# A change to a kernel

A Trainium2 kernel in Tile. Each change is traced through the code before it is run; then its result is given, and at the end why.

## The inputs

From the reference program:

~~~python
D_MODEL = 1024
BATCH = 1
SEQ = 512
DEPTH = 2
N_MIXERS = 2
SB_HEADS = 16
SB_HEAD_DIM = D_MODEL // SB_HEADS
Q_BLOCK = 128
D_RNN = (D_MODEL * 5) // 4
LRU_BLOCKS = 10
LRU_BLOCK_W = D_RNN // LRU_BLOCKS
CONV_W = 4
LRU_C = 8.0
D_FF = ((8 * D_MODEL // 3 + 127) // 128) * 128
N_SUB = 3
MACARON_W = 0.5
EPS = 1e-6
N_SB_LAYERS = (DEPTH + 1) // 2
N_LRU_LAYERS = DEPTH // 2
HEAD_DIM = 64
ROPE_THETA = 10000.0
RMS_EPS = 1e-6
N_BRANCH = 3
A_HEADS = 6
A_WIDTH = A_HEADS * HEAD_DIM
A_BLOCK = 256
A_TOPK = 3
A_QCHUNK = 32
B_HEADS = 6
B_WIDTH = B_HEADS * HEAD_DIM
B_KV_DIM = HEAD_DIM
B_TOPK = 256
B_IDX_HEADS = 4
B_IDX_DIM = HEAD_DIM
B_QCHUNK = 128
C_GROUPS = ((128, 1), (512, 4), (2048, 16))
C_SLOTS = 4
C_HEADS = C_SLOTS * len(C_GROUPS)
C_WIDTH = C_SLOTS * HEAD_DIM
C_BLOCK = 128
IN_WIDTH = sum(IN_SPLITS)
IN_OFFSETS = tuple(int(o) for o in np.cumsum(IN_SPLITS)[:-1])
_drawn_inputs = setup_inputs
def setup_inputs(seed=0):
    out = dict(first_inputs(seed))
    for name, value in second_inputs(seed + 1).items():
        if name != "x":
            out[name + "_2"] = value
    return out
def setup_inputs(seed=0):
    import zlib
    import numpy as np
    out = dict(_drawn_inputs(seed))
    spreads = {}
    factors = {'lru_b_r': 5.628, 'norm_g_2': 5.272, 'final_norm_g_2': 2.808}
    for name, (base, spread) in spreads.items():
        noise = np.random.default_rng([zlib.crc32(name.encode()), seed]).standard_normal(out[name].shape)
        drawn = base * np.exp(spread * noise) if base else spread * noise
        out[name] = jnp.asarray(drawn.astype(out[name].dtype))
    for name, factor in factors.items():
        out[name] = (out[name] * factor).astype(out[name].dtype)
    return out
~~~

## The kernel

This version passes the check below. Parts that the changes do not touch are left out, as marked.

~~~python
import contextlib
import heapq
import numpy as np
import concourse.bass as bass
from concourse import mybir
import concourse._compat as _compat
def _warn_once_fixed(msg, *args, **kwargs):
    pass
_compat.warn_once_per_call_stack = _warn_once_fixed
_compat.log.warn_once_per_call_stack = _warn_once_fixed
try:
    bass.log.warn_once_per_call_stack = _warn_once_fixed
except Exception:
    pass
F32 = mybir.dt.float32
F32R = mybir.dt.float32r
I32 = mybir.dt.int32
AF = mybir.ActivationFunctionType
OP = mybir.AluOpType
S = 512
D = 1024
KD = 8
DFF = 2816
KF = 22
DR = 1280
KR = 10
HD = 64
NEG = -1.0e30
FILL = -3.0e38
PICK = -3.3e38
O_AQ, O_AK, O_AV, O_AG = 0, 384, 768, 1152
O_BQ, O_BK, O_BV, O_BG = 1536, 1920, 1984, 2048
O_IQ, O_IK, O_IW = 2432, 2688, 2752
O_CQ, O_CK, O_CV, O_CG, O_MG = 2756, 3524, 4292, 5060, 5316
ROPE = np.concatenate([np.r_[16 * q:16 * q + 16, 32 + 16 * q:48 + 16 * q] for q in range(2)])
def span(a, n=128):
    return np.arange(a, a + n)
def ropecols(*starts):
    return np.concatenate([s + ROPE for s in starts])
def _each(br, *names):
    return [f"{n}{br}{m}" for m in range(KD) for n in names]
HYBRID_ORDER = (
# ... lines 43 to 45 left out
PAIRS = "A0 A1 A2 C00 C01 C10 C11 B0 C20 C21 B1 B2".split()
FIRST = {(0, 0): 6, (0, 1): 4, (1, 0): 4, (1, 1): 4}
STICK_ORDER = "v0 qk2 qk3 qk4 qk5 v1 qk6 qk7".split()
STICK_PARTS = range(0, 6), range(6, 8)
START = "c0 w0 c1 w1 c2 c3 w2 c4 w3 c5 c6 w4 m0 c7 w5 m1 m2 w6 m3 m4 w7 m5 m6 m7"
def segments():
    segs = []
    def ffn(l, i, mods):
        gu = [("ffn_w_gu", (l, i), span(128 * f + (DFF if u else 0))) for f in range(KF) for u in (0, 1)]
        n = FIRST[l, i]
        jobs = [("first", gu[:n], KD)]
        jobs += [(f"gu{j}", [gu[j]], KD) for j in range(n, 2 * KF)]
        jobs += [(f"dn{m}", [("ffn_w_down", (l, i), span(128 * m))], KF) for m in range(KD)]
        segs.append((f"ffn{l}{i}", jobs, mods))
    def mod(l, s, j, a, b):
        return ((l, s, j), a, b)
    ffn(0, 0, [mod(0, 0, 2, 0.16, 0.28), mod(0, 1, 1, 0.28, 0.40), mod(0, 1, 0, 0.40, 0.52), mod(0, 1, 2, 0.52, 0.64),
               mod(0, 2, 1, 0.68, 0.78), mod(0, 2, 0, 0.78, 0.88), mod(0, 2, 2, 0.88, 0.98)])
    def q(p):
        return ("sb_w_qkv", (0,), span(128 * p))
    def k(p):
        return ("sb_w_qkv", (0,), span(D + 128 * p))
# ... lines 68 to 74 left out
    for part, pairs in enumerate(STICK_PARTS):
# ... lines 76 to 80 left out
    def xb(n):
        return ("lru_w_in", (0,), span(DR + 128 * n))
# ... lines 83 to 98 left out
        def w(cols):
            return ("w_in_2", (l,), cols)
# ... lines 101 to 127 left out
LATE = {"ffn00": (0, 0), "sb": (0, 1), "ffn01": (0, 2), "ffn10": (1, 0), "lru": (1, 1), "ffn11": (1, 2)}
# ... lines 129 to 131 left out
    for name, jobs, _ in segs:
# ... lines 133 to 141 left out
def rows_of(job):
    return range(job[2]) if isinstance(job[2], int) else job[2]
# ... lines 144 to 200 left out
VECS = {}
# ... lines 202 to 206 left out
NVEC = _n
def pack_vecs(a):
    cols = [a["mod_b"].reshape(-1), a["norm_g"].reshape(-1), a["final_norm_g"].reshape(-1),
            a["norm_g_2"].reshape(-1), a["final_norm_g_2"].reshape(-1), a["lru_conv_w"].reshape(-1),
            a["lru_conv_b"].reshape(-1), a["lru_b_r"].reshape(-1), a["lru_b_i"].reshape(-1), a["lru_lambda"].reshape(-1)]
    return np.ascontiguousarray(np.concatenate(cols).reshape(NVEC, 128).T)
def constants():
# ... lines 214 to 226 left out
    sub = np.where((j % 4 == p % 4) & (j <= p), 0.0, NEG).astype(np.float32)
    stick = np.where(j >= p, 1.0, 0.0).astype(np.float32)
    sel = np.zeros((128, 256), np.float32)
    for s in range(4):
        for r in (s, 32 + s):
            sel[r, (s // 2) * 128 + (s % 2) * 64:(s // 2) * 128 + (s % 2) * 64 + 64] = 1.0
    return {
        "k_ident": ident,
        "k_rope": np.concatenate([rc, rs], 1),
        "k_mask": np.concatenate([zero, causal, prev, causal, sub, sel], 1),
        "k_stick": np.concatenate([zero, stick], 1),
    }
class Gen:
    def __init__(self, it):
        self.it = it
        self.done = False
class Kern:
    NSLOT = 74
    RAW = 4
    AHEAD = 4
    KEEP = 8
    PAIRS_IN = 5
    CHAIN = 3.4, 3.0, 1.0
    PACE = {"S": 3.2, "A": 5.0, "B": 8.0, "C0": 7.0, "C1": 6.5, "C2": 6.5}
    BANKS = {"mm": 4, "z": 2, "T": 1, "o": 1}
    def __init__(self, tc, io, upto=None):
        self.tc, self.nc, self.io = tc, tc.nc, io
        self.upto = upto
        self.vt = 0.0
        self.heap = []
        self.seq = 0
        self.uid = 0
        self.live = dict.fromkeys(self.BANKS, 0)
        self.lines = {t: [] for t in self.BANKS}
    def spawn(self, it, delay=0.0):
        g = Gen(it)
        if delay <= 0:
            self.step(g)
        else:
            self.seq += 1
            heapq.heappush(self.heap, (self.vt + delay, self.seq, g))
        return g
    def step(self, g):
        try:
            d = next(g.it)
        except StopIteration:
            g.done = True
            return
        self.seq += 1
        heapq.heappush(self.heap, (self.vt + d, self.seq, g))
    def pump(self):
        while self.heap and self.heap[0][0] <= self.vt:
            _, _, g = heapq.heappop(self.heap)
            self.step(g)
    def drain(self, cond=lambda: False):
        while self.heap and not cond():
            self.vt = max(self.vt, self.heap[0][0])
            _, _, g = heapq.heappop(self.heap)
            self.step(g)
    def need(self, cond):
        self.pump()
        if not cond():
            self.drain(cond)
        assert cond()
    def name(self, base):
        self.uid += 1
        return f"{base}_{self.uid}"
    def t(self, base="t", cols=512, dt=F32):
        return self.arena.tile([128, cols], dt, name=self.name(base), tag="t", bufs=self.NSLOT)
    def wide(self):
        return self.arena.tile([128, 1664], F32R, name=self.name("wide"), tag="wide", bufs=4)
    def tiny(self, base="s", cols=16, dt=F32):
        return self.small.tile([128, cols], dt, name=self.name(base), tag="s", bufs=40)
    def bank(self, tag):
        self.need(lambda: self.live[tag] < self.BANKS[tag])
        self.live[tag] += 1
        return self.psum.tile([128, 512], F32, name=self.name(tag), tag=tag, bufs=self.BANKS[tag])
    def get(self, tag):
        me = object()
        line = self.lines[tag]
        line.append(me)
        while line[0] is not me or self.live[tag] >= self.BANKS[tag]:
            yield 0.2
        line.pop(0)
        return self.bank(tag)
    def rel(self, tag, n=1):
        self.live[tag] -= n
    def mm(self, out, lhsT, rhs, start, stop, cost=None):
        if cost is None:
            n = 1
            for x in rhs.shape[1:]:
                n *= x
            cost = max(0.119, n * 0.00042)
            if lhsT.dtype == F32:
                cost = max(0.23, n * 0.00168)
        self.nc.tensor.matmul(out, lhsT, rhs, start=start, stop=stop, skip_group_check=True)
        self.vt += cost
    def transpose(self, out, in_):
        self.nc.tensor.transpose(out, in_, self.ident[:in_.shape[0], :in_.shape[0]])
        self.vt += 0.119
    def split(self, src, base="h", engine=None):
        h = self.t(base + "H", dt=F32R)
        self.nc.scalar.copy(h, src)
        l = self.t(base + "L", dt=F32R)
        (engine or self.nc.vector).tensor_tensor(l, src, h.bitcast(F32), OP.subtract)
        return h, l
    def stream_init(self, entries):
# ... lines 334 to 349 left out
    def stream_dma(self):
        nc = self.nc
        while self.e_dma < len(self.entries):
# ... lines 353 to 359 left out
            elif self.in_ring < self.RAW:
                raw = self.wpool.tile([128, 1024], F32, name=self.name("raw"), tag="raw", bufs=self.RAW)
# ... lines 362 to 373 left out
    def stream_step(self):
# ... lines 375 to 378 left out
        if e[0] == "mod":
            vec, m = e[1], e[2]
            if vec not in self.mods:
                self.mods[vec] = self.modp.tile([128, 8], F32, name=self.name("mod"), tag="mod", bufs=12)
# ... lines 383 to 386 left out
        else:
            j = self.w_conv % 2
            w = raw[j] if type(raw) is list else raw[:, 512 * j:512 * j + 512]
            h = self.wpool.tile([128, 512], F32R, name=self.name("wh"), tag="wh", bufs=self.AHEAD + 1)
            l = self.wpool.tile([128, 512], F32R, name=self.name("wl"), tag="wl", bufs=self.AHEAD + 1)
# ... lines 392 to 435 left out
    def shift_cols(self, at, n):
        cols = self.bank("T")
        for j in range(n):
            w = self.wshift[at, j // 4][:, 128 * (j % 4):128 * (j % 4) + 128]
            self.mm(cols[:, j:j + 1], w, self.ones[:, 0:1], j == 0, True)
        for j in range(0, n, 4):
            self.wshift.pop((at, j // 4))
        late = self.tiny("late", n)
        self.nc.scalar.copy(late, cols[:, 0:n])
        self.rel("T")
        return [late[:, j:j + 1] for j in range(n)]
    def ahead(self, c):
        while self.w_conv < c + 1 + self.look and self.e_conv < len(self.entries):
            self.stream_step()
    def take(self, n):
        c, o = divmod(self.slot, 4)
        self.ahead(c)
        self.parts.pop(c - 1, None)
        self.slot += n
        h, l = self.parts[c]
        return h[:, 128 * o:128 * (o + n)], l[:, 128 * o:128 * (o + n)]
    def job(self, name):
        j = self.jobs.pop(0)
        assert j[0] == name, (j[0], name)
        return j
# ... lines 461 to 488 left out
    def mod_end(self, vec, m, n):
        l, s, j = vec
        nc = self.nc
        out = self.mods[vec][:, m:m + n]
        nc.vector.tensor_tensor(out, out, self.vec("mod_b", 8 * (9 * l + 3 * s + j) + m, n), OP.add)
        if j == 1:
            nc.vector.scalar_tensor_tensor(out, out, 1.0, self.vec("norm_g", 8 * (3 * l + s) + m, n), OP.add, OP.mult)
        elif j == 2:
            nc.vector.tensor_scalar(out, out, 1.0, 1.0 if s == 1 else 0.5, OP.add, OP.mult)
    def mod_of(self, vec):
        assert (vec, KD - 1) in self.full, vec
        return self.mods[vec]
    def vec(self, name, a=0, n=None):
        o, w = VECS[name]
        return self.vecs[:, o + a:o + a + (w - a if n is None else n)]
# ... lines 504 to 517 left out
    def colsum(self, ps, col, tile, first):
        for b in range(4):
            self.mm(ps[:, col + b:col + b + 1], tile[:, 128 * b:128 * b + 128], self.ones[:, 0:1], first and b == 0, True)
    def rsqrt(self, v):
        nc = self.nc
        i = self.tiny("ri", 4, I32)
        nc.vector.tensor_scalar(i, v.bitcast(I32), 1, None, OP.logical_shift_right)
        y = self.tiny("ry", 4)
        nc.vector.tensor_scalar(y.bitcast(I32), i, -1.0, float(0x5F3759DF), OP.mult, OP.add)
        t = self.tiny("rt", 4)
        for _ in range(3):
            nc.vector.tensor_tensor(t, y, y, OP.mult)
            nc.vector.scalar_tensor_tensor(t, t, -0.5, v, OP.mult, OP.mult)
            nc.vector.scalar_tensor_tensor(y, t, 1.5, y, OP.add, OP.mult)
        return y
    def spread(self, y, tag):
        d = self.t("diag")
        for b in range(4):
            self.nc.vector.tensor_scalar(d[:, 128 * b:128 * b + 128], self.ident, y[:, b:b + 1], None, OP.mult)
        ps = self.bank(tag)
        return d, ps
    def spread_mm(self, d, ps):
        for b in range(4):
            self.mm(ps[:, 128 * b:128 * b + 128], self.ones, d[:, 128 * b:128 * b + 128], b == 0, True)
    def mean_eps(self, st):
        v = self.tiny("v", 4)
        self.nc.vector.tensor_scalar(v, st, 1.0 / D, 1e-6, OP.mult, OP.add)
        return v
# ... lines 546 to 565 left out
    def last_norm(self):
        nc = self.nc
        st, (y,) = self.stats()
        self.rel("z")
        d, bc = self.spread(y, "o")
        self.spread_mm(d, bc)
        g = self.vec("final_norm_g_2")
        for m in range(KD):
            o = self.t("out")
            nc.vector.scalar_tensor_tensor(o, self.x[m], g[:, m:m + 1], bc, OP.mult, OP.mult)
            nc.sync.dma_start(self.io["out"][m], o)
        self.rel("o")
    def h_high(self, kt, gs, shift, bc):
        nc = self.nc
        t = self.t("ht")
        nc.vector.scalar_tensor_tensor(t, self.x[kt], gs[:, kt:kt + 1], bc, OP.mult, OP.mult)
        h = self.t("hH", dt=F32R)
        l = self.t("hL", dt=F32R)
        s = shift[:, kt:kt + 1]
        nc.scalar.activation(h, t, AF.Identity, bias=s)
        self.h.append((h, l))
        return lambda: nc.vector.scalar_tensor_tensor(l, t, s, h.bitcast(F32), OP.add, OP.subtract)
# ... lines 588 to 598 left out
        def scale(m):
            while m < KD and ((0, 0, 1), m) not in self.full:
                self.stream_step()
# ... lines 602 to 672 left out
    def h_of(self, kt):
        self.need(lambda: len(self.h) > min(kt + 1, KD - 1))
        return self.h[kt]
    def whole(self, m):
# ... lines 677 to 684 left out
        if self.save:
            d = self.dram.tile([128, 512], F32, name=self.name("xd"), tag="xd", bufs=2 * KD)
# ... lines 687 to 734 left out
    def hmov(self, kt):
        return self.h[kt]
# ... lines 737 to 800 left out
        def mov(kt):
            self.need(lambda: kt in act)
            return act[kt]
# ... lines 804 to 813 left out
    def stack(self, top, low, base):
        out = []
        for e in range(2):
            t = self.t(base, dt=F32R)
            for part, src in enumerate((top, low)):
                self.nc.sync.dma_start(t[64 * part:64 * part + 64, :].bitcast(F32), src[64 * e:64 * e + 64, :].bitcast(F32))
            out.append(t)
        return out
    def stack_q(self, h, l):
        return self.stack(h, l, "qs")
    def stack_k(self, h, l):
        return list(zip(self.stack(h, h, "ks"), self.stack(l, l, "kl")))
    def score(self, z, q, k, qs, ks, first):
        self.mm(z, q[:, qs], k[0][:, ks], first, False)
        self.mm(z, q[:, qs], k[1][:, ks], False, True)
    def join(self, out, ps, e, view=lambda ap: (ap, ap)):
        nc = self.nc
        tmp = self.t("jt")
        a, b = 64 * e, 64 - 64 * e
        nc.scalar.copy(tmp[a:a + 64, :], ps[b:b + 64, :])
        yield 0.8
        nc.vector.tensor_tensor(out(a), tmp[a:a + 64, :], ps[a:a + 64, :], OP.add)
        self.rel("o")
        yield 0.8
    def evac_t(self, ps, moves):
        nc = self.nc
        def dst(t, o, n, step):
            if n == 1 or step == 1:
                return t[:, 128 * o:128 * (o + n)]
            v = t[:, 128 * o:128 * (o + step * (n - 1) + 1)]
            ap = [list(q) for q in v.ap]
            return bass.AP(tensor=v.tensor, offset=v.offset, ap=[ap[0], [128 * step, n], [1, 128]])
        def src(c, n, step):
            v = ps[:, c:c + 128 * n]
            return v if n == 1 or step == 1 else v.rearrange("p (n k) -> p n k", n=n)
        for c, n, pt, o, step in moves:
            nc.scalar.copy(dst(pt[0], o, n, step), src(c, n, step))
        yield 1.0
        for c, n, pt, o, step in moves:
            nc.vector.tensor_tensor(dst(pt[1], o, n, step), src(c, n, step), dst(pt[0], o, n, step).bitcast(F32), OP.subtract)
        self.rel("T")
    def pack_pair(self, e, o):
        return [[(e, 0), (e, 2)], [(e, 3)], [(e, 1), (o, 1)], [(o, 0), (o, 2)], [(o, 3)]]
    def causal_evac(self, ps, pack):
        moves = []
        c = 0
        for head, b in pack:
            if head not in self.pt:
                self.pt[head] = [self.wide(), self.wide()]
                self.left[head] = 4
            moves.append((c, b + 1, self.pt[head], b, 3))
            c += 128 * (b + 1)
        return self.evac_t(ps, moves)
    def causal_pv(self, head, v):
        ps = yield from self.get("o")
        pt = self.pt.pop(head)
        for kt in range(4):
            for part in range(2):
                self.mm(ps[:, 128 * kt:512], v(kt), pt[part][:, 512 * kt:512 * kt + 512 - 128 * kt], kt == 0 and part == 0, True)
        return ps
    def stick(self):
        nc = self.nc
        mask = self.t("stick")
        nc.sync.dma_start(mask, self.io["k_stick"])
        V = {}
        def v_evac(group, ps):
            for b in range(4):
                for j in range(2):
                    vt = self.t("v", dt=F32R)
                    v4 = vt.rearrange("p (h a d) -> p h a d", h=4, a=2)
                    src = ps[b][:, 256 * j:256 * j + 256].rearrange("p (h d) -> p h d", h=4)
                    nc.scalar.copy(v4[:, :, 0, :], src)
                    yield 0.4
                    nc.vector.tensor_tensor(v4[:, :, 1, :], src, v4[:, :, 0, :].bitcast(F32), OP.subtract)
                    V[2 * group + j, b] = vt
                    yield 0.4
                self.rel("mm")
        def stat(kt, b):
            return self.h[kt][0][:, 128 * b:128 * b + 128], self.h[kt][1][:, 128 * b:128 * b + 128]
        heads, O, outs, halves = {}, {}, {}, []
        self.pt, self.left = {}, {}
        queue = []
        def parts(src, late, tag):
            h = self.t("qkH", dt=F32R)
            l = self.t("qkL", dt=F32R)
            if late is None:
                nc.scalar.copy(h, src)
                yield 0.7
# ... lines 902 to 912 left out
        def qk_evac(p, qp, kp, late=(None, None), tag="mm"):
            qh, ql = yield from parts(qp, late[0], tag)
            kh, kl = yield from parts(kp, late[1], tag)
            qs = self.stack_q(qh, ql)
            yield 0.8
            ks = self.stack_k(kh, kl)
            yield 4.0
            for e in range(2):
                heads[2 * p + e] = (qs[e], ks[e])
            for pk in self.pack_pair(2 * p, 2 * p + 1):
                queue.append(pk)
        def unit(pk):
            z = yield from self.get("z")
            c = 0
            segs = []
            for head, b in pk:
                w = 128 * (b + 1)
                self.score(z[:, c:c + w], *heads[head], slice(128 * b, 128 * b + 128), slice(0, w), c == 0)
                segs.append((head, b, c, w))
                c += w
            keep = self.t("keep")
            nc.scalar.activation(keep, z, AF.Sigmoid, scale=-0.125)
            beta = self.t("beta")
            nc.scalar.activation(beta, z, AF.Sigmoid, scale=0.125)
            self.rel("z")
            yield 1.5
            R = self.t("R")
            for head, b, c, w in segs:
                dg = beta[:, c + w - 128:c + w]
                nc.gpsimd.affine_select(dg, dg, [[-1, 128]], OP.is_gt, 0.0, base=0, channel_multiplier=1)
                nc.vector.tensor_tensor_scan(R[:, c:c + w][:, ::-1], keep[:, c:c + w][:, ::-1],
                                             mask[:, 512 - w:512][:, ::-1], 1.0, op0=OP.mult, op1=OP.max)
            yield 2.1
            for head, b, c, w in segs:
                nc.vector.tensor_tensor(beta[:, c:c + w - 1], beta[:, c:c + w - 1], R[:, c + 1:c + w], OP.mult)
            yield 1.5
            T = yield from self.get("T")
            for i in range(4):
                self.transpose(T[:, 128 * i:128 * i + 128], beta[:, 128 * i:128 * i + 128])
            yield from self.causal_evac(T, pk)
            yield 1.0
            for head, b, c, w in segs:
                self.left[head] -= 1
                if self.left[head] == 0:
                    self.spawn(pv(head))
        def pv(head):
            e = head % 2
            while (head // 4, 3) not in V:
                yield 0.5
            ps = yield from self.causal_pv(head, lambda kt: V[head // 4, kt][:, 128 * (head % 4):128 * (head % 4) + 128])
            if head // 2 not in outs:
                outs[head // 2] = self.t("osum")
            out = outs[head // 2]
            yield 0.1
            yield from self.join(lambda a: out[a:a + 64, :], ps, e)
            halves.append(head // 2)
            if halves.count(head // 2) == 2:
                O[head // 2] = out
        def driver():
            while len(O) < 8:
                if queue:
                    self.spawn(unit(queue.pop(0)))
                    yield self.PACE["S"]
                else:
                    yield 0.5
# ... lines 978 to 982 left out
        for name in STICK_ORDER:
            n = int(name[-1])
            if name[0] == "v":
                banks = [self.bank("mm") for _ in range(4)]
                self.proj_tok(name, stat, [(b, True) for b in banks])
                self.spawn(v_evac(n, banks))
# ... lines 989 to 994 left out
        def mov(kt):
            self.need(lambda: kt in O)
            if kt not in split:
                split[kt] = self.split(O[kt], "o")
            return split[kt]
        self.quick = True
        self.gain = self.mod_of((0, 2, 1))
        for part in range(len(STICK_PARTS)):
# ... lines 1003 to 1012 left out
    def lru_consts(self):
        nc = self.nc
        lam = self.vec("lam")
        t = [self.const.tile([128, KR], F32, name=f"lru{i}") for i in range(6)]
        nc.scalar.activation(t[0], lam, AF.Abs)
        nc.scalar.activation(t[0], t[0], AF.Exp, scale=-1.0)
        nc.scalar.activation(t[0], t[0], AF.Ln, bias=1.0)
        nc.vector.tensor_scalar(t[1], lam, -1.0, 0.0, OP.mult, OP.max)
        nc.vector.tensor_tensor(t[1], t[1], t[0], OP.add)
        nc.vector.tensor_scalar(t[2], t[1], 0.5 * 8.0, None, OP.mult)
        nc.vector.tensor_scalar(t[3], t[2], -1.0, None, OP.mult)
        nc.vector.tensor_scalar(t[4], self.vec("b_r"), 0.5, None, OP.mult)
        nc.vector.tensor_scalar(t[5], self.vec("b_i"), 0.5, None, OP.mult)
        self.sp4, self.nsp4, self.hbr, self.hbi = t[2:]
# ... lines 1027 to 1074 left out
        def beta(n):
            nc.scalar.activation(om[n], om[n], AF.Sqrt)
            yield 1.0
            nc.vector.scalar_tensor_tensor(ix[n], ix[n], 0.5, om[n], OP.mult, OP.mult)
            nc.vector.tensor_tensor_scan(om[n], a_.pop(n), ix[n], 0.0, op0=OP.mult, op1=OP.add)
        def out(n, ps, tag="mm"):
            ge = self.t("ge")
            nc.scalar.activation(ge, ps, AF.Gelu_apprx_tanh)
            self.rel(tag)
            yield 0.8
            nc.vector.tensor_tensor(ge, ge, om.pop(n), OP.mult)
            ix.pop(n)
            yield 0.8
            h = self.t("yH", dt=F32R)
            nc.scalar.copy(h, ge)
            yield 0.8
            l = self.t("yL", dt=F32R)
            nc.vector.tensor_tensor(l, ge, h.bitcast(F32), OP.subtract)
            y[n] = (h, l)
        def second():
            self.need(lambda: len(om) == KR)
            bs = [self.spawn(beta(n)) for n in range(KR)]
            self.need(lambda: all(b.done for b in bs))
# ... lines 1098 to 1130 left out
                def mov(kt):
                    self.need(lambda: kt in y)
                    return y[kt]
# ... lines 1134 to 1138 left out
    def hybrid_consts(self):
        nc = self.nc
        self.causal, m = (self.t("hc", w) for w in (512, 384))
        self.sel = self.t("sel", 256, F32R)
        nc.sync.dma_start(self.causal, self.io["k_mask"][:, 0:512])
        nc.sync.dma_start(m, self.io["k_mask"][:, 512:896])
        sel = self.t("sel", 256)
        nc.sync.dma_start(sel, self.io["k_mask"][:, 896:1152])
        nc.scalar.copy(self.sel, sel)
        self.band, self.sub = m[:, 0:256], m[:, 256:384]
    def rope(self, ps, view=None):
# ... lines 1150 to 1160 left out
        l = self.t("rL", dt=F32R)
        src, hv, lv = (r, h, l) if view is None else (view[0](r), view[1](h), view[1](l))
        nc.scalar.copy(hv, src)
        yield 0.8
        nc.vector.tensor_tensor(lv, src, hv.bitcast(F32), OP.subtract)
        return h, l
    DILATED = (lambda t: t.rearrange("p (i r) -> p r i", r=4), lambda t: t.rearrange("p (r i) -> p r i", r=4))
    VIEWS = (None, DILATED, DILATED)
    def softmax(self, pk, key, mask, store=None, normal=True):
        nc = self.nc
        z = (yield from self.get("z"))
        T = self.t("T")
        n = len(pk)
        mx, sm = self.tiny("mx"), self.tiny("sm")
        segs = []
        c = 0
        for i, (head, b, ks) in enumerate(pk):
            w = ks.stop - ks.start
            q, k = key(head)
            self.score(z[:, c:c + w], q, k, slice(128 * b, 128 * b + 128), ks, i == 0)
            at = (mx[:, i:i + 1], sm[:, i:i + 1]) if store is None else store(head, b)
            segs.append((c, w, at))
            nc.vector.tensor_tensor_reduce(T[:, c:c + w], z[:, c:c + w], mask(head, b, w), 1.0, -3.0e38, OP.add, OP.max,
                                           accum_out=at[0])
            c += w
        self.rel("z")
        nm = self.tiny("nm")
        if store is None:
            nc.vector.tensor_scalar(nm[:, 0:n], mx[:, 0:n], -0.125, None, OP.mult)
        else:
            for i, (_, _, at) in enumerate(segs):
                nc.vector.tensor_scalar(nm[:, i:i + 1], at[0], -0.125, None, OP.mult)
        yield 1.3
        for i, (c, w, at) in enumerate(segs):
            nc.scalar.activation(T[:, c:c + w], T[:, c:c + w], AF.Exp, scale=0.125, bias=nm[:, i:i + 1], accum_out=at[1])
        yield 1.3
        if normal:
            rec = self.tiny("rec")
            nc.vector.reciprocal(rec[:, 0:n], sm[:, 0:n])
            for i, (c, w, at) in enumerate(segs):
                nc.scalar.mul(T[:, c:c + w], T[:, c:c + w], rec[:, i:i + 1])
            yield 0.9
        ps = (yield from self.get("T"))
        for i in range(0, segs[-1][0] + segs[-1][1], 128):
            self.transpose(ps[:, i:i + 128], T[:, i:i + 128])
        return ps
    def hybrid(self, l):
        nc = self.nc
        self.h, self.hnext, self.x = self.hnext, [], None
# ... lines 1210 to 1215 left out
        nc.sync.dma_start(self.rc, self.io["k_rope"][:, 0:512])
        nc.sync.dma_start(self.rs, self.io["k_rope"][:, 512:1024])
        q_, k_, outs, gsil, Y, merged = {}, {}, {}, {}, {}, {}
        waiting, queue = list(PAIRS), []
        iq, ik, iw, V, amask = {}, {}, {}, {}, {}
        done = {"A": 0, "B": 0, "C": 0}
        stat_m, stat_l = self.t("stat", 384), self.t("stat", 384)
        nc.gpsimd.memset(stat_m, 0.0)
        nc.gpsimd.memset(stat_l, 0.0)
        sm4 = stat_m.rearrange("p (b c) -> p b c", b=4)
        sl4 = stat_l.rearrange("p (b c) -> p b c", b=4)
        def stat(kt, b):
            return self.h[kt][0][:, 128 * b:128 * b + 128], self.h[kt][1][:, 128 * b:128 * b + 128]
        def stat_dilated(kt, b):
            return tuple(t.rearrange("p (i r) -> p r i", r=4)[:, b, :] for t in self.h[kt])
        def factors():
# ... lines 1232 to 1248 left out
            yd = self.dram.tile([4, 128], F32, name=self.name("yd"), tag="yd", bufs=2)
            y2 = self.iwp.tile([128, 12], F32, name=self.name("y2"), tag="y2", bufs=2)
# ... lines 1251 to 1255 left out
        def idx_evac(ps):
            kh, kl = yield from self.rope(ps[0])
            bk, ikk = self.stack_k(kh, kl)
            k_["B"] = bk
            ik[0] = ikk
            for j in (1, 2):
                h, lo = yield from self.rope(ps[j])
                a, b = self.stack_q(h, lo)
                iq[2 * j - 2], iq[2 * j - 1] = a, b
            yield 5.0
            iq["ready"] = True
        def v_evac(ps, tags, heads, key):
            for b in range(4):
# ... lines 1269 to 1280 left out
                if key == "AB":
                    iw[b] = self.iwp.tile([128, 4], F32, name=self.name("iw"), tag="iw", bufs=8)
# ... lines 1283 to 1286 left out
        def pair_evac(kind, j, qp, kp, view=None):
            qh, ql = yield from self.rope(qp, view)
            if kp is not None:
                kh, kl = yield from self.rope(kp, view)
            while waiting[0] != f"{kind}{j}":
                yield 1.0
            qs = self.stack_q(qh, ql)
# ... lines 1294 to 1297 left out
            yield 7.0
            waiting.pop(0)
            for e in range(2):
                q_[kind, 2 * j + e] = qs[e]
# ... lines 1302 to 1313 left out
        def choose():
            for b in (1, 2, 3):
                w = 128 * (b + 1)
                acc = self.t("pick")
                for i in range(4):
                    z = yield from self.get("z")
                    self.score(z[:, 0:w], iq[i], ik[0], slice(128 * b, 128 * b + 128), slice(0, w), True)
                    r = self.t("relu")
# ... lines 1322 to 1341 left out
        def keyed(hd):
            return q_[hd], k_[hd]
        def causal_mask(hd, b, w):
            if hd[0] == "B" and b:
                return amask[b][:, 0:w]
            return self.causal[:, 512 - w:512]
        def causal_unit(pk):
            ps = yield from self.softmax([(hd, b, slice(0, 128 * (b + 1))) for hd, b in pk], keyed, causal_mask)
            yield from self.causal_evac(ps, pk)
            yield 1.0
            for hd, b in pk:
                self.left[hd] -= 1
                if self.left[hd] == 0:
                    self.spawn(causal_out(hd))
        def causal_out(hd):
            kind, n = hd
            i = n if kind == "A" else 6
            ps = yield from self.causal_pv(hd, lambda kt: V["AB", kt][i // 4][:, 128 * (i % 4):128 * (i % 4) + 128])
            q_.pop(hd)
            k_.pop(hd)
            j = n // 2
            if n % 2 == 0:
                outs[kind, j] = self.t("o")
            o = outs[kind, j]
            yield 0.1
            yield from self.join(lambda a: o[a:a + 64, :], ps, n % 2)
            if n % 2:
                done[kind] += 1
                self.spawn(arrive(kind, j))
        def c_mask(hd, b, w):
            if hd[0] == "C2":
                return self.sub
            if w == 256:
                return self.band
            return self.causal[:, 384:512]
        def c_store(hd, b):
            c = 32 * int(hd[0][1]) + hd[1]
            return sm4[:, b, c:c + 1], sl4[:, b, c:c + 1]
        def c_keys(hd, b):
            if hd[0] == "C0" and b:
                return slice(128 * b - 128, 128 * b + 128)
            return slice(128 * b, 128 * b + 128)
        def c_unit(pk):
            ps = yield from self.softmax([(hd, b, c_keys(hd, b)) for hd, b in pk], keyed, c_mask, c_store, False)
            hd, b0 = pk[0]
            near = hd[0] == "C0"
            if hd not in self.pt:
                self.pt[hd] = [self.wide(), self.wide()]
                self.left[hd] = 2 if near else 1
            pt = self.pt[hd]
            moves = ([(0, 3, pt, 0, 1)] if b0 == 0 else [(0, 4, pt, 3, 1)]) if near else [(0, 4, pt, 0, 1)]
            yield from self.evac_t(ps, moves)
            yield 1.0
            self.left[hd] -= 1
            if self.left[hd] == 0:
                self.spawn(c_out(hd))
        def c_out(hd):
            kind, n = hd
            pt = self.pt.pop(hd)
            ps = yield from self.get("o")
            v = [V["C1" if kind == "C2" else kind, kt][kind == "C2"][:, 128 * n:128 * n + 128] for kt in range(4)]
            for kt in range(4):
                for part in range(2):
                    if kind == "C0":
                        w = 256 if kt < 3 else 128
                        src = pt[part][:, 256 * kt:256 * kt + w]
                        self.mm(ps[:, 128 * kt:128 * kt + w], v[kt], src, kt == 0 and part == 0, True)
                    else:
                        self.mm(ps[:, 128 * kt:128 * kt + 128], v[kt], pt[part][:, 128 * kt:128 * kt + 128], kt == 0 and part == 0, True)
            q_.pop(hd)
            k_.pop(hd)
            j = n // 2
            if n % 2 == 0:
                outs[kind, j] = self.t("oc")
            o = outs[kind, j]
            yield 0.1
            g = int(kind[1])
            tmp = self.t("jt")
            a, b = 64 * (n % 2), 64 - 64 * (n % 2)
            nc.scalar.copy(tmp[a:a + 64, :], ps[b:b + 64, :])
            yield 0.8
            view = self.VIEWS[g]
            dst, s0, s1 = o[a:a + 64, :], tmp[a:a + 64, :], ps[a:a + 64, :]
            if view is not None:
                dst, s0, s1 = view[0](dst), view[1](s0), view[1](s1)
            nc.vector.tensor_tensor(dst, s0, s1, OP.add)
            self.rel("o")
            yield 0.5
            if n % 2:
                done["C"] += 1
                if done["C"] == 6:
                    self.spawn(mixture())
        def mixture():
            row = {}
# ... lines 1436 to 1438 left out
            for which, st in (("m", sm4), ("l", sl4)):
                ps = yield from self.get("T")
                for b in range(4):
                    self.transpose(ps[0:96, 128 * b:128 * b + 128], st[:, b, :])
                for g in range(3):
                    row[which, g] = r = self.t("row")
                    dst, src = r[0:4, :], ps[32 * g:32 * g + 4, :]
                    view = self.VIEWS[g]
                    if view is not None:
                        dst, src = view[0](dst), view[1](src)
                    nc.scalar.copy(dst, src)
# ... lines 1450 to 1452 left out
            R = slice(0, 4)
# ... lines 1454 to 1466 left out
                nc.vector.tensor_tensor(row["m", g][R], row["m", g][R], top[R], OP.mult)
                nc.scalar.copy(wt[g][R], row["m", g][R])
                yield 0.8
                nc.vector.tensor_tensor(wt[g][32:36], row["m", g][R], wt[g][R].bitcast(F32), OP.subtract)
            yield 0.8
            for j in range(2):
                y = outs["C", j] = self.t("o")
                for g in range(3):
                    ps = yield from self.get("o")
                    self.mm(ps, self.sel[:, 128 * j:128 * j + 128], wt[g], True, True)
                    o = outs.pop((f"C{g}", j))
                    yield 0.3
                    if g == 0:
                        nc.vector.tensor_tensor(y, o, ps, OP.mult)
                        self.rel("o")
                    else:
                        nc.vector.tensor_tensor(o, o, ps, OP.mult)
                        self.rel("o")
                        nc.gpsimd.tensor_tensor(y, y, o, OP.add)
                    yield 1.0
                yield from arrive("C", j)
        def gate_evac(kind, j, ps):
            g = self.t("g")
            nc.vector.tensor_tensor(g, ps, inv["row"], OP.mult)
            self.rel("mm")
            yield 0.8
            th = self.t("th")
            nc.scalar.activation(th, g, AF.Tanh, scale=0.5)
            yield 0.8
            nc.vector.scalar_tensor_tensor(th, th, 1.0, g, OP.add, OP.mult)
            gsil[kind, j] = th
            yield from arrive(kind, j)
        def arrive(kind, j):
            if (kind, j) in gsil and (kind, j) in outs:
                o, g = outs.pop((kind, j)), gsil.pop((kind, j))
                nc.vector.scalar_tensor_tensor(o, o, 0.5, g, OP.mult, OP.mult)
                yield 0.8
                h = self.t("yH", dt=F32R)
                nc.scalar.copy(h, o)
                yield 0.8
                lo = self.t("yL", dt=F32R)
                nc.vector.tensor_tensor(lo, o, h.bitcast(F32), OP.subtract)
                Y[kind, j] = (h, lo)
        def ready(kind):
            if kind == "B" and len(amask) < 3:
                return False
            return ("AB" if kind in "AB" else "C0" if kind == "C0" else "C1", 3) in V
        def driver():
            while True:
                if queue and ready(queue[0][1][0][0][0]):
                    f, pk = queue.pop(0)
                    self.spawn(f(pk))
                    yield self.PACE[pk[0][0][0]]
                else:
                    if not waiting and not queue:
                        return
                    yield 0.5
# ... lines 1524 to 1526 left out
        tags = ["mm", "z", "z", "T"]
        banks = [self.bank(t) for t in tags]
        self.proj_tok("vab", stat, [(b, True) for b in banks])
        self.spawn(v_evac(banks, tags, 7, "AB"))
# ... lines 1531 to 1535 left out
        def finished():
            return sum(done.values())
        def reload():
            self.xd = xd
            self.load_x()
            if "x" in inv:
                g = self.vec("final_norm_g")
                for m in range(KD):
                    nc.vector.scalar_tensor_tensor(self.x[m], self.x[m], g[:, m:m + 1], inv["x"], OP.mult, OP.mult)
            if l == 0:
                self.gain = self.vec("norm_g_2", 8, 8)
        def mg_evac(br, m, ps):
            th = self.t("sig")
            nc.vector.tensor_tensor(th, ps, inv["row"], OP.mult)
            self.rel("mm")
            yield 0.8
            nc.scalar.activation(th, th, AF.Tanh, scale=0.5)
            sig[br, m] = th
# ... lines 1554 to 1572 left out
        BR = (("A", 3), ("B", 3), ("C", 2))
# ... lines 1574 to 1607 left out
        def mov(kt):
            self.need(lambda: type(merged[kt]) is tuple)
            return merged[kt]
# ... lines 1611 to 1619 left out
    def load_x(self):
        self.x = []
        for m in range(KD):
            x = self.t("x")
            self.nc.sync.dma_start(x, self.xd[m])
            self.x.append(x)
        self.xd = []
    def run(self):
        tc, nc = self.tc, self.nc
        with contextlib.ExitStack() as es:
            ent = es.enter_context
            self.const = ent(tc.tile_pool(name="const", bufs=1))
            self.modp = ent(tc.tile_pool(name="modp", bufs=1))
            self.small = ent(tc.tile_pool(name="small", bufs=1))
            self.iwp = ent(tc.tile_pool(name="iwp", bufs=1))
            self.wpool = ent(tc.tile_pool(name="wpool", bufs=1))
            self.arena = ent(tc.tile_pool(name="arena", bufs=1))
            self.psum = ent(tc.tile_pool(name="psum", bufs=1, space=bass.MemoryType.PSUM))
            self.dram = ent(tc.tile_pool(name="dram", bufs=1, space=bass.MemoryType.DRAM))
            self.body()
    def body(self):
# ... lines 1641 to 1650 left out
        self.vecs = self.const.tile([128, NVEC], F32, name="vecs")
        self.ident = self.const.tile([128, 128], F32, name="ident")
        self.ones = self.const.tile([128, 128], F32, name="ones")
        self.cact = self.const.tile([128, 1024], F32, name="cact")
        def shown(name):
            if self.upto == name:
                for m in range(KD):
                    nc.sync.dma_start(self.io["out"][m], self.x[m])
                return True
        for l in range(2):
            for i in range(2):
                self.jobs = self.segs[f"ffn{l}{i}"]
                if (l, i) == (1, 1):
                    self.twice = self.save = True
                    self.fgain = self.modp.tile([128, 8], F32, name="gain")
                    nc.vector.tensor_tensor(self.fgain, self.vec("final_norm_g"), self.vec("norm_g_2", 0, 8), OP.mult)
                self.ffn(l, i)
                if shown(f"ffn{l}{i}"):
                    return
                if i:
                    continue
                if l == 0:
                    self.jobs = self.segs["sb"]
                    self.stick()
                else:
                    with self.tc.manual_schedule():
                        self.lru_consts()
                    self.jobs = self.segs["lru"]
                    self.lru()
                if shown("sb" if l == 0 else "lru"):
                    return
        self.hybrid_consts()
        for l in range(2):
            self.jobs = self.segs[f"hy{l}"]
            self.hybrid(l)
            if shown(f"hy{l}"):
                return
        self.last_norm()
def host_arrays(a, entries, n=None):
    return {
        "ws": pack(entries, a, n),
        "vecs": pack_vecs(a),
        "crow": a["c"].reshape(1, D),
        "xT": np.ascontiguousarray(a["x"][0].T.reshape(KD, 128, S)),
        **constants(),
    }
def kernel(**inputs):
    import concourse.bacc as bacc
    import concourse.tile as tile
    from concourse.bass_utils import run_bass_kernel_spmd
    a = {k: np.asarray(v) for k, v in inputs.items()}
    arrays = host_arrays(a, layout(segments()))
    nc = bacc.Bacc("TRN2", target_bir_lowering=False, num_devices=1, dynamic_dma_scratch_size=4096)
    io = {n: nc.dram_tensor(n, v.shape, mybir.dt.from_np(v.dtype), kind="ExternalInput").ap() for n, v in arrays.items()}
    io["out"] = nc.dram_tensor("out", (KD, 128, S), F32, kind="ExternalOutput").ap()
    with tile.TileContext(nc) as tc:
        Kern(tc, io).run()
    r = run_bass_kernel_spmd(nc, [arrays], core_ids=[0])
# ... lines 1709 to 1711 left out
~~~

## The check

Each version is built for the chip and then run in the instruction-level simulator with its race detector on. The run must end, and the outputs must be finite and agree with the reference within bounds. A version can fail by a data race, a semaphore race, a deadlock, NaN or inf, wrong values, a read of memory that it has not written, or a refusal by the build. The simulator fills memory that was never written with NaN and refuses most reads of bytes that still belong to an earlier tile. Tile gives a tile its slot at its first write; tiles of one tag take their slots in the order in which the code first writes them, while other ready work may be reordered; a deadlock over slots is found when the kernel is built. The race detector takes semaphore waits and drains, with what follows from them, as order. Queue order serves between TensorE's matmuls and transposes, except in the row-tile case below; on another engine it does not order a compute instruction's write after an earlier compute instruction's read, whatever the distance. It also counts as data races, when nothing orders them, two engines on one PSUM bank and 32-partition quadrant, reads included; two matmuls from different row tiles of one tiling mode into one bank and quadrant; and two Pool instructions in which different Q7 cores both read or both write the same 16 partitions, the cores being counted from each operand's start partition. A wait on an engine's compute instruction covers its earlier compute instructions. Most reads of SBUF or PSUM bytes last written under another tensor's name are refused, padding included.

## Change 1, to the kernel above

~~~diff
--- before.py
+++ after.py
@@ -248,6 +248,7 @@
     PAIRS_IN = 5
     CHAIN = 3.4, 3.0, 1.0
     PACE = {"S": 3.2, "A": 5.0, "B": 8.0, "C0": 7.0, "C1": 6.5, "C2": 6.5}
+    LAG = {"T": 4.0, "o": 3.0, "bank": 1.5}
     BANKS = {"mm": 4, "z": 2, "T": 1, "o": 1}
     def __init__(self, tc, io, upto=None):
         self.tc, self.nc, self.io = tc, tc.nc, io
@@ -258,6 +259,7 @@
         self.uid = 0
         self.live = dict.fromkeys(self.BANKS, 0)
         self.lines = {t: [] for t in self.BANKS}
+        self.line, self.apart = [], set()
     def spawn(self, it, delay=0.0):
         g = Gen(it)
         if delay <= 0:
@@ -311,6 +313,13 @@
         return self.bank(tag)
     def rel(self, tag, n=1):
         self.live[tag] -= n
+    def room(self, heads):
+        me = object()
+        self.line.append(me)
+        while self.line[0] is not me or len(self.apart | set(heads)) > 2:
+            yield 0.2
+        self.line.pop(0)
+        self.apart |= set(heads)
     def mm(self, out, lhsT, rhs, start, stop, cost=None):
         if cost is None:
             n = 1
@@ -833,8 +842,8 @@
         nc.scalar.copy(tmp[a:a + 64, :], ps[b:b + 64, :])
         yield 0.8
         nc.vector.tensor_tensor(out(a), tmp[a:a + 64, :], ps[a:a + 64, :], OP.add)
+        yield self.LAG["bank"]
         self.rel("o")
-        yield 0.8
     def evac_t(self, ps, moves):
         nc = self.nc
         def dst(t, o, n, step):
@@ -851,6 +860,7 @@
         yield 1.0
         for c, n, pt, o, step in moves:
             nc.vector.tensor_tensor(dst(pt[1], o, n, step), src(c, n, step), dst(pt[0], o, n, step).bitcast(F32), OP.subtract)
+        yield self.LAG["bank"]
         self.rel("T")
     def pack_pair(self, e, o):
         return [[(e, 0), (e, 2)], [(e, 3)], [(e, 1), (o, 1)], [(o, 0), (o, 2)], [(o, 3)]]
@@ -870,6 +880,7 @@
         for kt in range(4):
             for part in range(2):
                 self.mm(ps[:, 128 * kt:512], v(kt), pt[part][:, 512 * kt:512 * kt + 512 - 128 * kt], kt == 0 and part == 0, True)
+        self.apart.discard(head)
         return ps
     def stick(self):
         nc = self.nc
@@ -922,6 +933,7 @@
             for pk in self.pack_pair(2 * p, 2 * p + 1):
                 queue.append(pk)
         def unit(pk):
+            yield from self.room([head for head, _ in pk])
             z = yield from self.get("z")
             c = 0
             segs = []
@@ -945,12 +957,12 @@
             yield 2.1
             for head, b, c, w in segs:
                 nc.vector.tensor_tensor(beta[:, c:c + w - 1], beta[:, c:c + w - 1], R[:, c + 1:c + w], OP.mult)
-            yield 1.5
+            yield 1.5 + self.LAG["T"]
             T = yield from self.get("T")
             for i in range(4):
                 self.transpose(T[:, 128 * i:128 * i + 128], beta[:, 128 * i:128 * i + 128])
             yield from self.causal_evac(T, pk)
-            yield 1.0
+            yield self.LAG["o"] - self.LAG["bank"]
             for head, b, c, w in segs:
                 self.left[head] -= 1
                 if self.left[head] == 0:
@@ -1168,6 +1180,7 @@
     VIEWS = (None, DILATED, DILATED)
     def softmax(self, pk, key, mask, store=None, normal=True):
         nc = self.nc
+        yield from self.room([head for head, _, _ in pk])
         z = (yield from self.get("z"))
         T = self.t("T")
         n = len(pk)
@@ -1200,6 +1213,7 @@
             for i, (c, w, at) in enumerate(segs):
                 nc.scalar.mul(T[:, c:c + w], T[:, c:c + w], rec[:, i:i + 1])
             yield 0.9
+        yield self.LAG["T"]
         ps = (yield from self.get("T"))
         for i in range(0, segs[-1][0] + segs[-1][1], 128):
             self.transpose(ps[:, i:i + 128], T[:, i:i + 128])
@@ -1219,6 +1233,7 @@
         waiting, queue = list(PAIRS), []
         iq, ik, iw, V, amask = {}, {}, {}, {}, {}
         done = {"A": 0, "B": 0, "C": 0}
+        part = {}
         stat_m, stat_l = self.t("stat", 384), self.t("stat", 384)
         nc.gpsimd.memset(stat_m, 0.0)
         nc.gpsimd.memset(stat_l, 0.0)
@@ -1348,7 +1363,7 @@
         def causal_unit(pk):
             ps = yield from self.softmax([(hd, b, slice(0, 128 * (b + 1))) for hd, b in pk], keyed, causal_mask)
             yield from self.causal_evac(ps, pk)
-            yield 1.0
+            yield self.LAG["o"] - self.LAG["bank"]
             for hd, b in pk:
                 self.left[hd] -= 1
                 if self.left[hd] == 0:
@@ -1361,11 +1376,12 @@
             k_.pop(hd)
             j = n // 2
             if n % 2 == 0:
-                outs[kind, j] = self.t("o")
-            o = outs[kind, j]
+                part[kind, j] = self.t("o")
+            o = part[kind, j]
             yield 0.1
             yield from self.join(lambda a: o[a:a + 64, :], ps, n % 2)
             if n % 2:
+                outs[kind, j] = part.pop((kind, j))
                 done[kind] += 1
                 self.spawn(arrive(kind, j))
         def c_mask(hd, b, w):
@@ -1391,7 +1407,7 @@
             pt = self.pt[hd]
             moves = ([(0, 3, pt, 0, 1)] if b0 == 0 else [(0, 4, pt, 3, 1)]) if near else [(0, 4, pt, 0, 1)]
             yield from self.evac_t(ps, moves)
-            yield 1.0
+            yield self.LAG["o"] - self.LAG["bank"]
             self.left[hd] -= 1
             if self.left[hd] == 0:
                 self.spawn(c_out(hd))
@@ -1408,6 +1424,7 @@
                         self.mm(ps[:, 128 * kt:128 * kt + w], v[kt], src, kt == 0 and part == 0, True)
                     else:
                         self.mm(ps[:, 128 * kt:128 * kt + 128], v[kt], pt[part][:, 128 * kt:128 * kt + 128], kt == 0 and part == 0, True)
+            self.apart.discard(hd)
             q_.pop(hd)
             k_.pop(hd)
             j = n // 2
@@ -1425,8 +1442,8 @@
             if view is not None:
                 dst, s0, s1 = view[0](dst), view[1](s0), view[1](s1)
             nc.vector.tensor_tensor(dst, s0, s1, OP.add)
+            yield self.LAG["bank"]
             self.rel("o")
-            yield 0.5
             if n % 2:
                 done["C"] += 1
                 if done["C"] == 6:
@@ -1470,7 +1487,7 @@
                 nc.vector.tensor_tensor(wt[g][32:36], row["m", g][R], wt[g][R].bitcast(F32), OP.subtract)
             yield 0.8
             for j in range(2):
-                y = outs["C", j] = self.t("o")
+                y = self.t("o")
                 for g in range(3):
                     ps = yield from self.get("o")
                     self.mm(ps, self.sel[:, 128 * j:128 * j + 128], wt[g], True, True)
@@ -1484,6 +1501,7 @@
                         self.rel("o")
                         nc.gpsimd.tensor_tensor(y, y, o, OP.add)
                     yield 1.0
+                outs["C", j] = y
                 yield from arrive("C", j)
         def gate_evac(kind, j, ps):
             g = self.t("g")
@@ -1671,7 +1689,8 @@
                     continue
                 if l == 0:
                     self.jobs = self.segs["sb"]
-                    self.stick()
+                    with self.tc.manual_schedule(engines={mybir.EngineType.PE}):
+                        self.stick()
                 else:
                     with self.tc.manual_schedule():
                         self.lru_consts()
@@ -1682,7 +1701,8 @@
         self.hybrid_consts()
         for l in range(2):
             self.jobs = self.segs[f"hy{l}"]
-            self.hybrid(l)
+            with self.tc.manual_schedule(engines={mybir.EngineType.PE}):
+                self.hybrid(l)
             if shown(f"hy{l}"):
                 return
         self.last_norm()
~~~

### Trace

1. Hunks in order.
- `LAG`: constants in virtual time.
- `__init__`: `self.line`, `self.apart`.
- `room`: a gate on heads in flight, limit 2.
- `join`: `rel("o")` moves behind a 1.5 yield.
- `evac_t`: `rel("T")` moves behind a 1.5 yield.
- `causal_pv`: `apart.discard(head)`.
- `unit`: `room` first, longer yields; tags "z", "T", "wide".
- `softmax`: `room` first, 4.0 yield before `get("T")`.
- `hybrid`: new dict `part`.
- `causal_unit`, `c_unit`: yield 1.0 becomes 1.5.
- `causal_out`: tile kept in `part`, put into `outs` after `join`.
- `c_out`: `discard(hd)`, later `rel("o")`.
- `mixture`: `outs["C", j]` set after the g loop.
- `body`: `manual_schedule(engines={PE})` round `stick` and `hybrid`.
No engine instruction, operand or shape is added; trace order and the PE scheduling mode change.

2. Is `part` shadowed? `causal_pv` is a method with its own `part`. `c_out` binds `for part in range(2)` as a local. `causal_out` never assigns the name, so it sees the dict, unless a left-out line of `hybrid` rebinds it. In `stick`, `for part in range(len(STICK_PARTS))` is a different function. Lines 1524 to 1619 of `hybrid` are partly left out; none printed rebinds it.

3. Can `room` stall in `stick`? Packs for p=0: [(0,0),(0,2)], [(0,3)], [(0,1),(1,1)], [(1,0),(1,2)], [(1,3)]. `apart` goes {0},{0},{0,1},{0,1},{0,1}; all five enter. First pack of p=1, head 2: the union has size 3, so it spins until `pv(0)` discards 0. Head 0 has four blocks, 0,2,3,1, all already admitted, so `left[0]` reaches 0 without any unit behind the gate. `pv(0)` needs `(0, 3) in V`, from "v0", first in `STICK_ORDER`. Then {1,2}; pack [(2,1),(3,1)] needs 1 gone, and head 1's packs are all admitted. Middle: head 8 needs `V[2,3]` from "v1", traced by the main loop, whose `self.bank("mm")` depends on `qk_evac` releases through `parts`, not on units. Last: heads 14, 15 finish, `apart` is empty. The gate always opens.

4. The same in `hybrid`. Heads are tuples such as ("A",0). `causal_out` discards through `causal_pv(hd, ...)`, `c_out` discards after its matmuls. "C0" heads have `left = 2`, C1 and C2 have 1. The queueing in `pair_evac` is left out; `c_unit` takes `hd, b0 = pk[0]`, so a pack is one head. `driver` spawns only packs whose `ready` holds, and units at the gate do not hold back `choose`. A waiting unit has taken no bank, since `room` precedes `get("z")`. No cycle at trace level.

5. Tag "wide", 4 slots, now that PE order is trace order. A head takes 2 tiles at its first `causal_evac`. The third head is admitted only after `self.apart.discard(head)`, which follows the tracing of all 8 matmuls that read `pt`. So head 2's first write into slots 0,1 (ScalarE copy, VectorE subtract) waits on releases that depend on matmuls traced earlier than head 2's transposes. The PE order meets those matmuls first. At most 4 wide tiles are open in trace order; the gate closes this.

6. PSUM tags. "z" 2, "T" 1, "o" 1, "mm" 4: 8 banks, unchanged. A new tile is made only after `rel`, and each moved `rel` is later than before and still behind the last traced reader: in `join` behind `tensor_tensor(out(a), ...)`, in `evac_t` behind the subtract loop, in `c_out` behind the add. Is a slot first written out of order? In `unit`, `get("z")` is followed by `score` with no yield and `get("T")` by transposes; in `causal_pv`, `get("o")` is followed by `mm`. `spread` creates the bank before `spread_mm`, outside the changed code. Every wait for a bank therefore points backwards in trace order. Semaphores stay with Tile; a longer yield removes none.

7. Does `bank()` through `need` hang with later releases? `self.bank(t)` for ["mm","z","z","T"] at the start of `hybrid` drains the heap until `live` falls; a generator paused at `yield self.LAG["bank"]` is on the heap and releases on its next step. In `get`, the loop condition already ensures room, yet `need` calls `pump()` first, which can step another generator; `line.pop(0)` has run, so the next in line could also pass and take the single bank. Test: the inner waiter is stepped only when its time is due; it takes the bank, the outer `need` then finds `cond()` false and drains until the inner one releases. The inner one depends on nothing held by the outer for "T" or "o". It ends and the assert holds.

8. Even/odd order in `causal_out`. `o = part[kind, j]` for odd n needs the even head to have created it. The even head's last pack is third, the odd head's fifth; all units have equal yields and FIFO lines, so the even `causal_out` gets "o" first, and creates `part[kind, j]` with no yield after `causal_pv` returns. The odd head gets "o" only after the even `join` released it, so rows 0:64 are traced before rows 64:128, and `outs[kind, j]` is set when both are. The nested case of step 7 could swap them only if both wait in line at once and `pump` steps the odd one first; that would raise a KeyError, but the two are spawned several time units apart.

9. Double `arrive`. `gate_evac` and `causal_out` both call it; the `in gsil and in outs` test and both pops run with no yield between, so exactly one call acts. With `outs` filled late, a gate that comes early finds nothing and the later `arrive` acts on a complete tile. `mixture` likewise: `y` is written for g=0,1,2 before `outs["C", j] = y`. In `c_out`, `done["C"]` counts after the final add; `outs.pop((f"C{g}", j))` finds six finished tiles.

10. Tag "t", `NSLOT = 74`. Longer lags keep `beta` or `T` alive longer, but units blocked in `room` have allocated nothing, and at most five packs are in flight: 15 tiles in `stick`. What can pile up is stacked q/k, 6 tiles a pair. In `stick` a pair now takes about 5×3.2 plus gate stalls near 25 to 30 units, while the main loop traces projections. Worst case: 16 `h`, 16 V, 8 `x`, up to 8 osum, about 12 unit tiles, mask: 61, plus 6 per waiting pair and 4 in `parts`. More than two waiting pairs passes 74. With PE fixed, a slot freed only by a later-traced matmul would deadlock at build if that matmul, or one traced before it, needs the tile that waits. Any throttle (lines 978 to 982 and 989 to 994, and the use of `PAIRS_IN` and `finished` in `hybrid`) is left out, so the total cannot be formed; the question stays open on printed lines. Osum and waiting pairs trade against each other, which lowers the peak.

11. `manual_schedule(engines=...)`: `body` already uses the method without arguments; the keyword's definition is not printed.

12. Weighing. No fault follows for certain. Possible, in order: a build deadlock over "t" slots under fixed PE order (step 10), a refusal of the keyword (step 11), a KeyError (step 8). The riskiest new dependence is a third head's first write into a "wide" slot, closed by `len(self.apart | set(heads)) > 2` with the discard after the matmuls. The version is expected to pass, with the slot deadlock the main alternative.

Verdict before the run: it passes the check (chance of passing: 62 in 100).

### Result

The version passed the check.

## Why change 1 passed

A near version read memory that it had not written, or went out of bounds:

~~~text
RuntimeError: Attempt to read data for sbuf tensor o_4232_19272 (id: 3660) accessed memory that's potentially conflicting with
  - sw_4233_19274 (line 297, 
~~~

From that version to this one:

~~~diff
--- before.py
+++ after.py
@@ -1234,4 +1234,5 @@
         iq, ik, iw, V, amask = {}, {}, {}, {}, {}
         done = {"A": 0, "B": 0, "C": 0}
+        part = {}
         stat_m, stat_l = self.t("stat", 384), self.t("stat", 384)
         nc.gpsimd.memset(stat_m, 0.0)
@@ -1376,9 +1377,10 @@
             j = n // 2
             if n % 2 == 0:
-                outs[kind, j] = self.t("o")
-            o = outs[kind, j]
+                part[kind, j] = self.t("o")
+            o = part[kind, j]
             yield 0.1
             yield from self.join(lambda a: o[a:a + 64, :], ps, n % 2)
             if n % 2:
+                outs[kind, j] = part.pop((kind, j))
                 done[kind] += 1
                 self.spawn(arrive(kind, j))
@@ -1486,5 +1488,5 @@
             yield 0.8
             for j in range(2):
-                y = outs["C", j] = self.t("o")
+                y = self.t("o")
                 for g in range(3):
                     ps = yield from self.get("o")
@@ -1500,4 +1502,5 @@
                         nc.gpsimd.tensor_tensor(y, y, o, OP.add)
                     yield 1.0
+                outs["C", j] = y
                 yield from arrive("C", j)
         def gate_evac(kind, j, ps):
~~~

The weak place is `arrive`, which `gate_evac` also calls. It tests only `(kind, j) in gsil and (kind, j) in outs`, then reads all 128 rows in `scalar_tensor_tensor(o, o, 0.5, g, ...)`. The rule comes from the code: a key in `outs` that `arrive` tests must mean that the tile's last write is traced. `outs[kind, j] = part.pop((kind, j))` behind the odd head's `join`, and `outs["C", j] = y` behind the g loop, make it so.

The near version published the tile at creation. Its message refuses a read of SBUF tensor `o_4232` over bytes of `sw_4233`, another tile's data. The name fits `self.t("o")` in `causal_out` or `mixture`; the message does not say which. In `causal_out` the even head writes rows 0:64, and a gate that lands in the 0.1 + 0.8 of yields between the odd head's `o = outs[kind, j]` and its add makes `arrive` read rows 64:128 unwritten. An earlier pop would have raised a KeyError while tracing. In `mixture` a gate that lands between the creation of `y` and its g = 0 multiply makes `arrive` read all of `y` unwritten.

The kernel before the change has the same early `outs` lines. No printed line guards them, so likely only trace timing kept the gate outside those windows, and the `LAG` yields and `room` moved the timing.

On a chip. No chip run of this version is shown, and a pass in the simulator leaves that open.

The trace in hindsight. Step 9 decided it: "a gate that comes early finds nothing" is the protection that the near version lacked. Step 12 ranked the "wide" slot as riskiest instead; no run tests that gate's removal.

Step 10 set its threshold too high: "More than two waiting pairs passes 74". By its own sum, 61 + 4 + 12 = 77, so two pairs already pass it. Its worst case also takes about 12 unit tiles, where the same step had counted up to 15.

The pass settles, for this build, the "t" slot deadlock, the `engines=` keyword, the KeyError of step 8 and the shadowing of `part`. Steps 2, 3, 4, 8 and 10 rested on left-out lines, and step 11 on a definition that is not printed; the 25 to 30 units in step 10 were a guess.

To carry over. When a change shifts the yields of trace-time generators, check every dict that another generator tests as a sign of readiness: unless another test guards the tile, the key must be set after the tile's last write is traced, or with no yield between the two, not when the tile is created and yields follow.
